# A change to a kernel

A Trainium2 kernel in raw Bass. Each change is traced through the code before it is run; then its result is given, and at the end why.

## The inputs

From the reference program:

~~~python
D_MODEL = 1024
BATCH = 1
SEQ = 256
DEPTH = 2
GRID_W = 64
CTX_LEN = 256
CONV_WIDTH = 3
D_CONV = 512
N_DIFF_HEADS = 4
DIFF_QK_DIM = 64
DIFF_V_DIM = 128
D_ATTN = N_DIFF_HEADS * DIFF_V_DIM
N_FOURIER_GROUPS = 8
FOURIER_GROUP = D_MODEL // N_FOURIER_GROUPS
D_FF = 4 * D_MODEL
Q_BLOCK = 128
ROPE_BASE = 10000.0
LN_EPS = 1e-6
SUBLN_EPS = 1e-5
DEEPNORM_ALPHA = (2.0 * DEPTH) ** 0.25
DEEPNORM_BETA = (8.0 * DEPTH) ** -0.25
N_EVEN = (DEPTH + 1) // 2
N_ODD = DEPTH // 2
COL_CONV = 3 * D_CONV
COL_Q = N_DIFF_HEADS * 2 * DIFF_QK_DIM
COL_K = N_DIFF_HEADS * 2 * DIFF_QK_DIM
COL_V = D_ATTN
Q0 = COL_CONV
K0 = Q0 + COL_Q
V0 = K0 + COL_K
D_IN = V0 + COL_V
N_MIXERS = 2
N_LAYERS_A = (DEPTH + 1) // 2
N_LAYERS_B = DEPTH // 2
FOX_HEADS = 16
FOX_HEAD_DIM = D_MODEL // FOX_HEADS
FOX_IN = 4 * D_MODEL + FOX_HEADS
RET_HEADS = 4
RET_QK_DIM = D_MODEL // RET_HEADS
RET_V_DIM = 2 * D_MODEL // RET_HEADS
RET_CHUNK = 128
N_GROUPS = 4
EXPERTS_PER_GROUP = 8
TOP_K = 2
EPS = 1e-6
def setup_inputs(seed=0):
    out = dict(first_inputs(seed))
    for name, value in second_inputs(seed + 1).items():
        if name != "x":
            out[name + "_2"] = value
    return out
def setup_inputs(seed=0):
    import zlib
    import numpy as np
    out = dict(_drawn_inputs(seed))
    spreads = {}
    factors = {'ada_b': 3.352,
     'lambda_qk': 6.393,
     'subln_g': 8.0,
     'ret_gn_gain_2': 5.215,
     'norm_mix_2': 3.089,
     'router_group_b_2': 5.549,
     'router_expert_b_2': 7.617,
     'norm_final_2': 2.88}
    for name, (base, spread) in spreads.items():
        noise = np.random.default_rng([zlib.crc32(name.encode()), seed]).standard_normal(out[name].shape)
        drawn = base * np.exp(spread * noise) if base else spread * noise
        out[name] = __import__('jax').numpy.asarray(drawn.astype(out[name].dtype))
    for name, factor in factors.items():
        out[name] = (out[name] * factor).astype(out[name].dtype)
    return out
~~~

## The kernel

This version passes the check below. Parts that the changes do not touch are left out, as marked.

~~~python
import math
from contextlib import ExitStack
import numpy as np
import concourse.bass as bass
from concourse import mybir
P = 128
D = 1024
KT = D // P
SEQ = 256
TT = SEQ // P
GRID_W = 64
DEPTH = 2
D_CONV = 512
N_DIFF = 4
DIFF_QK = 64
FF = 4 * D
FOX_HEADS = 16
FOX_DIM = D // FOX_HEADS
RET_HEADS = 4
RET_V_TILES = 4
E = 32
# ... lines 22 to 25 left out
PAIRS = E // 2
UNIT = 32
SHARES = (UNIT, 2 * UNIT, 3 * UNIT)
SLOTS = P // 2
FURTHER = SEQ // SLOTS - 1
ROUND_KEY = PAIRS * P
# ... lines 32 to 34 left out
CHUNK = 256
RING = 4
# ... lines 37 to 70 left out
for _name, _n in ([("vecs", 2), ("x", 4), ("ctx", 4), ("u", 1), ("ada_0", 4), ("u_var", 1), ("uc", 1), ("ada_1", 4),
# ... lines 72 to 74 left out
                   ("fox_norm", 1), ("forget", 1), ("fox_in", 32), ("fox_attn", 40), ("fox_out", 8),
                   ("moe_norm_0", 1), ("router_0", 2), ("hn_0", 4), ("combine_0", 4),
                   ("ret_norm", 1), ("ret_in", 48), ("ret_scores", 4), ("ret_pv", 8), ("gn_mean", 4), ("gn_var", 4),
                   ("ret_out", 8), ("moe_norm_1", 1), ("router_1", 2), ("hn_1", 4), ("combine_1", 4),
# ... lines 79 to 81 left out
def build(nc, A, out):
    f32, f32r, i32, u32 = mybir.dt.float32, mybir.dt.float32r, mybir.dt.int32, mybir.dt.uint32
    ALU, ACT, AX = mybir.AluOpType, mybir.ActivationFunctionType, mybir.AxisListType
    ds = bass.ds
    with ExitStack() as ctx:
# ... lines 87 to 91 left out
        def S(name):
            if name not in sems:
                sems[name] = ctx.enter_context(nc.semaphore(name))
            return sems[name]
        dense_w = sb("dense_w", [P, RING, KT, CHUNK])
        expert_w = sb("expert_w", [P, 6, KT * 512])
# ... lines 98 to 112 left out
        ew = expert_w[:, :, :].rearrange("p s n -> p (s n)")
        def K(name, n=None):
            at, w = CONSTS[name]
            return const[:, at:at + (n or w)]
        def part(t, at, *shape):
            n = int(np.prod(shape))
            v = t[:, at:at + n]
            if len(shape) == 2:
                return v.rearrange("p (a b) -> p a b", a=shape[0])
# ... lines 122 to 127 stand in the diff
        squares = part(wk, 4096, KT, SEQ)
        pd = part(wk, 6144, TT, 512)
        rstd = part(wk, 7168, SEQ)
        sub_rstd = [part(wk, 7424, SEQ), rstd]
        rope_a = part(wk, 7680, SEQ)
        rope_b = part(wk, 7936, SEQ)
# ... lines 134 to 137 left out
        x_tok = part(ew, 0, TT, D)
        ctx_tok = part(ew, 2048, TT, D)
        ctxT = part(ew, 4096, KT, SEQ)
        uc = part(ew, 6144, KT, SEQ)
        proj = part(ew, 8192, 16, SEQ)
        kraw = part(ew, 12288, 4, SEQ)
        qrot = [part(ew, 13312, 4, SEQ), part(wk, 10240, 4, SEQ)]
        kall = part(ew, 14336, 4, 512)
        v_all = part(ew, 16384, 4, 512)
        cat = part(ew, 18432, KT, SEQ)
        pdT = part(ew, 20480, 2, 4, SEQ)
        expd = part(ew, 22528, 2, 2, 512)
        dft_mid = part(ew, 16384, KT, TT, 256)
        spectrum = part(ew, 20480, KT, SEQ)
        def parts(name, place, at, shape):
            t = nc.alloc_sbuf_tensor_at(name, [P] + shape, f32r, offset=start_of[place] + 4 * at)
            return t[tuple(slice(None) for _ in range(len(shape) + 1))]
        w_high = parts("w_high", "expert_w", 0, [RING, KT * CHUNK])
        w_low = parts("w_low", "dense_w", 0, [RING, KT, CHUNK])
        hidden = part(ew, 8192, 32, SEQ)
        hidden_low = parts("hidden_low", "expert_w", 8192, [32, SEQ])
        hidden_high = parts("hidden_high", "expert_w", 16384, [32, SEQ])
        u_parts = {"mlp": (parts("u_high_mlp", "work", 4096, [KT, SEQ]), parts("u_low_mlp", "work", 0, [KT, SEQ])),
                   "second": (parts("u_high", "expert_w", 8192, [KT, SEQ]), parts("u_low", "expert_w", 10240, [KT, SEQ]))}
        fq = [part(ew, 12288, 8, SEQ), part(ew, 14336, 8, SEQ)]
        fk = [part(ew, 16384, 8, SEQ), part(ew, 18432, 8, SEQ)]
        PAD = [FOX_DIM, 0]
        fv = part(ew, 20480, TT, D)
        fgate = part(ew, 22528, KT, SEQ)
# ... lines 167 to 172 left out
        xg = part(wk, 2048, KT, P)
        xg_more = part(wk, 3072, KT, P)
# ... lines 175 to 194 left out
        rv = part(ew, 16384, TT, 2048)
        rqk = part(ew, 20480, 16, SEQ)
# ... lines 197 to 205 left out
        share = part(wk, 11200, 6, PAIRS)
        of_group = part(wk, 8704, TT * EPG, GROUPS)
        over = part(wk, 8768, 2 * PAIRS, 3)
# ... lines 209 to 212 left out
        rt = sb("rt", [P, 40])
        rel = sb("rel", [P, 2, TT])
        rel_more = sb("rel_more", [P, 2, TT])
        more_i = sb("more_i", [P, 3 * PAIRS], i32)
        zrow = sb("zrow", [P, E])
        onehot_g = sb("onehot_g", [P, TT, GROUPS])
# ... lines 219 to 225 stand in the diff
            return vec[:, at:at + 1]
        def mcol(l, at, c=0):
            return mod[:, l, at, c:c + 1]
        NORMS = ["u", "uc", "post1_0", "mod2_0", "post2_0", "mod1_1", "post1_1", "mod2_1", "post2_1"]
        ALL_NORMS = NORMS + ["fox_norm", "moe_norm_0", "ret_norm", "moe_norm_1", "final_norm"]
        def norm_affine(name):
# ... lines 232 to 267 left out
        DENSE = []
        n_rot = len(FIRST) // RING - 1
        kg = 0
        for name, w, rot, wide, tile in [
                ("mix", A["w_out_mix"][0], 1, 0, "mix"),
                ("w1_0", A["mlp_w1"][0], 4, 0, "w1_0"), ("w2_0", A["mlp_w2"][0], 4, 1, "w2_0"),
                ("fourier", A["w_out_fourier"][0], 1, 0, "fourier"),
                ("w1_1", A["mlp_w1"][1], 4, 0, "w1_1"), ("w2_1", A["mlp_w2"][1], 4, 1, "w2_1"),
                ("fox_in", A["fox_w_in_2"][0], 4, 0, "fox_in"), ("fox_out", A["fox_w_out_2"][0], 1, 0, "fox_out"),
                ("ret_in", A["ret_w_in_2"][0], 6, 0, "ret_in"), ("ret_out", A["ret_w_out_2"][0], 2, 1, "ret_out")]:
            DENSE.append(dict(name=name, w=w, rot=rot, wide=wide, tile=tile, rot0=n_rot, kg0=kg))
            n_rot += rot
            kg += 4 * (rot - 1) * wide
        DN = {m["name"]: m for m in DENSE}
        split0 = {}
        for m in DENSE:
            if m["name"] in ("w1_0", "w2_0", "w1_1", "w2_1", "fox_in", "ret_in"):
                split0[m["name"]] = 4 * sum(DN[n]["rot"] for n in split0)
        def wait_release(sp, m, i, j):
            last = isinstance(i, int) and i == m["rot"] - 1
            if m["wide"] and not last:
                sp.wait_ge(kgroup_used, m["kg0"] + 4 * i + j + 1)
            elif m["wide"]:
                sp.wait_ge(tile_ready, TILES[m["tile"]] + 2 * j + 2)
            else:
                sp.wait_ge(tile_ready, TILES[m["tile"]] + 8 * i + 2 * j + 2)
        def wait_chunk(pe, m, i, j):
            pe.wait_ge(dense_in[j], 16 * (m["rot0"] + i + 1))
        def split_high(act, name, i, j):
            wait_chunk(act, DN[name], i, j)
            nc.scalar.activation(w_high[:, j, :], dense_w[:, j].rearrange("p k n -> p (k n)"), ACT.Copy).then_inc(
                S("w_high_ready"), 1)
        def split_low(dve, name, i, j):
            dve.wait_ge(S("w_high_ready"), split0[name] + 4 * i + j + 1)
            flat = dense_w[:, j].rearrange("p k n -> p (k n)")
            nc.vector.tensor_tensor(w_low[:, j].rearrange("p k n -> p (k n)"), flat, w_high[:, j, :].bitcast(f32), ALU.subtract).then_inc(
                S("w_split"), 1)
        def ahead(name, after, i, j):
            i, j = i + (j + 2) // RING, (j + 2) % RING
            if isinstance(i, int) and i == DN[name]["rot"]:
                return (after, 0, j) if after else None
            return name, i, j
        def wait_first_release(sp, name, i, j):
            if name == "ada":
                sp.wait_ge(tile_ready, ada_tiles(i)[j // 2] + 1)
            elif i < 2:
                sp.wait_ge(tile_ready, in_tile(8 * i + 2 * j + 1) + 1)
            else:
                sp.wait_ge(tile_ready, kv_tile(4 * j + 3) + 1)
        block = ctx.enter_context(nc.Block())
        @block.sync
        def _(sp):
            def load_chunk(m, i, j):
                w = m["w"]
                if m["wide"]:
                    src = w[ds(i * D, D), j * CHUNK:(j + 1) * CHUNK]
                else:
                    src = w[:, ds(i * RING * CHUNK + j * CHUNK, CHUNK)]
                sp.dma_start(dense_w[:, j], src.rearrange("(k p) n -> p k n", p=P)).then_inc(dense_in[j], 16)
            def first_rotation(n):
                for j in range(RING):
                    if n:
                        wait_release(sp, DENSE[n - 1], DENSE[n - 1]["rot"] - 1, j)
                    load_chunk(DENSE[n], 0, j)
            def other_rotations(n):
                m = DENSE[n]
                if m["rot"] > 1:
                    with sp.Fori(1, m["rot"]) as i:
# ... lines 336 to 352 stand in the diff
            for at, (name, i, j) in enumerate(FIRST):
                w = {"ada": A["ada_w"][i // 6], "w_in": A["w_in"][0], "mix": A["w_out_mix"][0]}[name]
                if at >= RING:
                    wait_first_release(sp, *FIRST[at - RING])
                c0 = (i % 6) * RING * CHUNK + j * CHUNK
                sp.dma_start(dense_w[:, at % RING], w[:, c0:c0 + CHUNK].rearrange("(k p) n -> p k n", p=P)).then_inc(
                    dense_in[at % RING], 16)
            n_of = {m["name"]: n for n, m in enumerate(DENSE)}
            for name in ("w1_0", "w2_0", "fourier", "w1_1", "w2_1"):
                first_rotation(n_of[name])
                other_rotations(n_of[name])
            for name in ("fox_in", "fox_out"):
# ... lines 365 to 389 stand in the diff
                sp.wait_ge(S("out_act"), t + 1)
                sp.wait_ge(S("out_dve"), t + 1)
                sp.dma_start(out[0, t * P:(t + 1) * P, :], out_tok[:, t]).then_inc(S("out_stored"), 16)
            sp.wait_ge(S("out_stored"), 16 * TT)
        @block.tensor
        def _(pe):
            mm = nc.tensor.matmul
            ident = K("ident")
            def linear(name, tile, rot, rhs, at=0, hook=None, dyn=None):
                m = DN[name]
                def rotation(i):
                    for j in range(RING):
                        wait_chunk(pe, m, at + i, j)
                        for n in range(2):
                            t = tile + 2 * j + n
                            open_bank(pe, t, i)
                            for k in range(KT):
                                if hook is not None:
                                    hook(j, n, k)
                                last = mm(bank(t)[:, 0:SEQ], dense_w[:, j, k, n * P:(n + 1) * P], rhs[:, k, :],
                                          start=k == 0, stop=k == KT - 1)
                            last.then_inc(tile_ready, 1)
                if rot == 1:
                    rotation(0)
                else:
                    if hook is not None:
                        rotation(0)
                        hook = None
                        with pe.Fori(1, rot) as i:
                            rotation(i)
                    else:
                        with pe.Fori(0, rot) as i:
                            rotation(i)
            def token_major(name, tile, rot, at, lhs, tts):
                m = DN[name]
                def rotation(i):
                    for j in range(RING):
                        wait_chunk(pe, m, at + i, j)
                        for tt in range(tts):
                            t = tile + j * tts + tt
                            open_bank(pe, t, i)
                            for k in range(KT):
                                last = mm(bank(t)[:, 0:CHUNK], lhs[:, k, tt * P:(tt + 1) * P], dense_w[:, j, k, :],
                                          start=k == 0, stop=k == KT - 1)
                            last.then_inc(tile_ready, 1)
                if rot == 1:
                    rotation(0)
                else:
                    with pe.Fori(0, rot) as i:
                        rotation(i)
            def three(out, w_part, x_part, hook, start=True, stop=True, tokens_still=False):
                for p, (wp, xp) in enumerate(((0, 0), (1, 0), (0, 1))):
                    for k in range(KT):
# ... lines 443 to 445 left out
                        last = mm(out, x if tokens_still else w, w if tokens_still else x,
# ... lines 447 to 450 left out
            def linear_split(name, tile, rot, x, at=0, norm=None):
# ... lines 452 to 462 left out
                if norm:
                    rotation(0, norm)
                    with pe.Fori(1, rot) as i:
                        rotation(i, None)
                elif rot == 1:
                    rotation(0, None)
                else:
                    with pe.Fori(0, rot) as i:
                        rotation(i, None)
            def token_major_split(name, tile, rot, at, x):
# ... lines 473 to 481 left out
                if rot == 1:
                    rotation(0)
                else:
                    with pe.Fori(0, rot) as i:
                        rotation(i)
            def wide_split(name, tile, x, groups, ready):
                def group(g, start, stop):
                    for j in range(RING):
                        pe.wait_ge(S("w_split"), split0[name] + 4 * g + j + 1)
                        for n in range(2):
# ... lines 492 to 494 left out
                            def x_part(part, k):
# ... lines 496 to 498 left out
                                return x[part][:, ds(at, 1), :].rearrange("p a n -> p (a n)")
# ... lines 500 to 507 left out
                with pe.Fori(1, groups - 1) as g:
# ... lines 509 to 512 left out
            def wide(name, tile, rhs, groups, ready):
                m = DN[name]
                def group(g, start, stop):
                    for j in range(RING):
                        wait_chunk(pe, m, g, j)
                        for n in range(2):
# ... lines 519 to 521 left out
                            for k in range(KT):
                                at = g * KT + k
                                rh = rhs[:, at, :] if isinstance(at, int) else rhs[:, ds(at, 1), :].rearrange("p a n -> p (a n)")
# ... lines 525 to 574 left out
            mm(bank(t + 1)[:, 0:N_ROW], K("ones")[0:1, :], rows_in[0:1, :], start=True, stop=True).then_inc(tile_ready, 1)
# ... lines 576 to 597 left out
            def ada_fold(r, i=0):
                for q in range(2):
                    rows, t = ada_tiles(r)[q], ada_tiles(r)[2 + q]
                    open_bank(pe, t, 2 * i)
                    pe.wait_ge(evacuated[rows % BANKS], rows // BANKS + 1 + 2 * i)
# ... lines 603 to 639 left out
            for j in range(RING):
                at = FIRST.index(("w_in", 2, j))
                pe.wait_ge(dense_in[at % RING], 16 * (at // RING + 1))
                for x in range(4):
                    t = kv_tile(4 * j + x)
                    open_bank(pe, t)
                    for k in range(KT):
                        if j < 2:
                            n, src = x // 2, (u, uc)[x % 2]
                            last = mm(bank(t)[:, 0:SEQ], dense_w[:, at % RING, k, n * P:(n + 1) * P], src[:, k, :],
                                      start=k == 0, stop=k == KT - 1)
                        else:
                            src, tt = (u, uc)[x // 2], x % 2
# ... lines 653 to 659 left out
            for n in range(8):
# ... lines 661 to 666 left out
                src = proj[:, 12 + n, :] if n < 4 else kraw[:, n - 4, :]
                mm(bank(t)[:, 0:SEQ], K("swap"), src, start=True, stop=True).then_inc(tile_ready, 1)
# ... lines 669 to 673 left out
            for step in range(N_DIFF + 2):
# ... lines 675 to 700 left out
                if step >= 2:
# ... lines 702 to 705 left out
                    mm(bank(t)[:, 0:SEQ], K("mean_v"), sq_o[g % 2], start=True, stop=True).then_inc(tile_ready, 1)
# ... lines 707 to 721 left out
            for g in range(KT):
# ... lines 723 to 725 left out
                for tt in range(TT):
                    last = mm(bank(t)[:, tt * 256:(tt + 1) * 256], u[:, g, tt * P:(tt + 1) * P], dft[:, 0:2 * P],
                              start=True, stop=True)
                last.then_inc(tile_ready, 1)
            for g in range(KT):
# ... lines 731 to 733 left out
                for tt in range(TT):
                    for cs in range(2):
                        at = 2 * P + (2 * cs + tt) * SEQ
                        last = mm(bank(t)[:, 0:SEQ], dft_mid[:, g, tt, cs * P:(cs + 1) * P], dft[:, at:at + SEQ],
# ... lines 738 to 747 left out
            for k in range(KT):
                pe.wait_ge(S("fox_norm_out"), k + 1)
                last = mm(bank(t)[0:FOX_HEADS, 0:SEQ], forget_w[:, k, :], u[:, k, :], start=k == 0, stop=k == KT - 1)
# ... lines 751 to 761 left out
            for step in range(FOX_HEADS // 2 + 1):
                if step < FOX_HEADS // 2:
                    for a in range(2):
                        t = T1 + fox_tile(step, a)
                        open_bank(pe, t)
                        for qt, (c0, nk) in enumerate(((0, P), (P, SEQ))):
                            mm(bank(t)[:, c0:c0 + nk], fq[a][:, step, qt * P:(qt + 1) * P], fk[a][:, step, 0:nk],
                               start=True, stop=False)
                            last = mm(bank(t)[:, c0 + nk - P:c0 + nk], ident, K("causal"), start=False, stop=True)
                        last.then_inc(tile_ready, 1)
                if step >= 1:
# ... lines 773 to 784 left out
                    for kt, q0 in ((0, 0), (1, P)):
                        for a in range(2):
                            lo = a * FOX_DIM
                            c0 = (2 * g + a) * FOX_DIM
                            rows = fpT[:, a, 0:SEQ] if kt == 0 else fpT[:, a, SEQ:SEQ + P]
                            last = mm(bank(t)[lo:lo + FOX_DIM, q0:SEQ], fv[:, kt, c0:c0 + FOX_DIM], rows,
                                      start=kt == 0, stop=kt == 1)
                    last.then_inc(tile_ready, 1)
            linear("fox_out", TILES["fox_out"], 1, fgate,
                   hook=lambda j, n, k: wait_evac(pe, T1 + fox_tile(k, 4)) if j == 0 and n == 0 else None)
            def experts(l):
# ... lines 796 to 800 left out
                for tt in range(TT):
                    for k in range(KT):
                        last = mm(bank(t)[:, tt * NR:(tt + 1) * NR], u[:, k, tt * P:(tt + 1) * P], router_w[:, l, k, :],
# ... lines 804 to 816 left out
                mm(bank(t)[:, 0:E], K("before"), pick_e[:, 2, 0, :], start=True, stop=True)
                mm(bank(t)[:, E:2 * E], K("ones"), pick_e[:, 2, 0, :], start=True, stop=False)
                mm(bank(t)[:, E:2 * E], K("before"), pick_e[:, 2, 1, :], start=False, stop=True)
                mm(bank(t)[:, 2 * E:3 * E], K("ones"), pick_e[:, 2, 0, :], start=True, stop=False)
                mm(bank(t)[:, 2 * E:3 * E], K("ones"), pick_e[:, 2, 1, :], start=False, stop=True).then_inc(tile_ready, 1)
                A0 = TILES[f"combine_{l}"]
                total, free = [bank(A0 + q) for q in range(4)], [bank(A0 + 4 + q) for q in range(4)]
                for q in range(4):
                    open_bank(pe, A0 + q)
                    mm(total[q][:, :], ident, h[:, 2 * q:2 * q + 2, :].rearrange("p k n -> p (k n)"), start=True, stop=False)
# ... lines 827 to 831 left out
                def gather(source, done):
                    for k in range(KT):
                        for tt in range(TT):
                            last = mm(free[k // 4][:, (k % 4) * P:(k % 4 + 1) * P], hn_tok[:, tt, k * P:(k + 1) * P],
                                      source[:, tt, :], start=tt == 0, stop=tt == TT - 1)
                    last.then_inc(done, 1)
                def tiles_of(first):
# ... lines 839 to 848 stand in the diff
                    for tt in range(TT):
                        last = nc.tensor.transpose(free[3][:, tt * P:(tt + 1) * P], source[:, tt, :], ident)
                    last.then_inc(done, 1)
                def turn_hidden(done):
                    for f in range(4):
                        last = nc.tensor.transpose(free[2][:, f * P:(f + 1) * P], hid[:, f * P:(f + 1) * P], ident)
# ... lines 855 to 861 stand in the diff
                                last = mm(free[2 + half][cols, :], hidT[:, f, cols], expert_w[:, 4 + half, at:at + 512],
                                          start=f == 0, stop=f == 3)
                    return last
                def add_up(done):
                    for k in range(KT):
                        last = mm(total[k // 2][:, (k % 2) * SEQ:(k % 2 + 1) * SEQ], y_sb[:, k * P:(k + 1) * P],
                                  pick_wT.rearrange("p t n -> p (t n)"), start=False, stop=False)
                    last.then_inc(done, 1)
                for _ in range(WARM):
                    mm(free[3][:, 0:SEQ], ident, K("rope_cos"), start=True, stop=True)
# ... lines 872 to 879 stand in the diff
                    n_more = pe.value_load(more_i[0:1, ds(i, 1)], min_val=0, max_val=FURTHER)
                    first_rows = pe.value_load(more_i[0:1, ds(i + 2 * PAIRS, 1)], min_val=UNIT, max_val=P - UNIT)
                    with pe.If(n_more > 0):
                        before = pe.value_load(more_i[0:1, ds(i + PAIRS, 1)], min_val=0, max_val=2 * SEQ // SLOTS)
                        with pe.Fori(0, FURTHER) as r:
                            with pe.If(r < n_more):
                                c = before + r
                                tokens_there()
                                pe.wait_ge(S(f"more_pick_ready_{l}"), c + 1)
# ... lines 889 to 899 stand in the diff
                                turn_hidden(S(f"more_hidden_turned_{l}"))
                                pe.wait_ge(S(f"more_hidT_{l}"), c + 1)
                                pe.wait_ge(S(f"more_pick_wT_{l}"), c + 1)
                                down(16 * (n + 1)).then_inc(S(f"more_down_{l}"), 1)
                                pe.wait_ge(S(f"more_y_act_{l}"), c + 1)
                                pe.wait_ge(S(f"more_y_dve_{l}"), c + 1)
                                add_up(S(f"more_added_{l}"))
# ... lines 907 to 918 stand in the diff
                    turn_hidden(S("hidden_turned"))
                    pe.wait_ge(S("hidT_ready"), n + 1)
                    pe.wait_ge(S("pick_wT_ready"), n + 1)
                    for first in SHARES:
                        with pe.If(first_rows == first):
                            down(16 * (n + 1), first).then_inc(expert_used, 1)
                    pe.wait_ge(S("pick_ready"), (PAIRS + 1) * l + i + 2)
                    gather(pick, S("gathered"))
# ... lines 927 to 932 stand in the diff
                pe.wait_ge(S("xg_dve"), (PAIRS + 1) * (l + 1))
            experts(0)
            rms_norm("ret_norm")
            R = TILES["ret_in"]
            linear_split("ret_in", R, 2, u_parts["second"], norm="ret_norm")
            token_major_split("ret_in", R + 16, 2, 2, u_parts["second"])
            linear_split("ret_in", R + 32, 2, u_parts["second"], at=4)
            pe.wait_ge(S("rotated"), 2)
            for hd in range(RET_HEADS):
                t = TILES["ret_scores"] + hd
                open_bank(pe, t)
                for jt, (c0, i0, n) in enumerate(((0, 0, SEQ), (SEQ, P, P))):
                    for s in range(2):
                        last = mm(bank(t)[:, c0:c0 + n], rqk[:, 8 + 2 * hd + s, jt * P:(jt + 1) * P],
# ... lines 947 to 950 left out
            for n in range(8):
# ... lines 952 to 955 left out
                for s in range(2):
                    c0 = (2 * n + s) * P
                    mm(bank(t)[:, s * SEQ:(s + 1) * SEQ], rv[:, 0, c0:c0 + P], r_s[:, hd, 0:SEQ], start=True, stop=False)
                    last = mm(bank(t)[:, s * SEQ + P:(s + 1) * SEQ], rv[:, 1, c0:c0 + P], r_s[:, hd, SEQ:SEQ + P],
# ... lines 960 to 967 left out
            keep_warm(TILES["ret_out"], 2 * WARM)
            wide("ret_out", TILES["ret_out"], rgate, 2, lambda g: pe.wait_ge(S("ret_gated"), 8 * g + 8))
# ... lines 970 to 980 left out
        def _(act):
            fn = nc.scalar.activation
            def copy_out(t, dst, src, func=None, scale=1.0):
                wait_tile(act, t)
                return evac(fn(dst, src, func or ACT.Copy, scale=scale), t)
            def square(name, src, wait_piece):
                for p in range(4):
                    wait_piece(p)
                    fn(squares[:, 2 * p:2 * p + 2, :], src[:, 2 * p:2 * p + 2, :], ACT.Square).then_inc(S("squares"), 1)
            def deviation(dst, t, eps=0):
                wait_tile(act, t)
                at = CONSTS["eps"][0] + eps
                evac(fn(dst, bank(t)[:, 0:SEQ], ACT.Sqrt, bias=const[:, at:at + 1]), t)
# ... lines 994 to 1002 left out
            def ln_out(name, dst, done):
                scale, shift = norm_affine(name)
                for k in range(KT):
                    act.wait_ge(S("standardized"), KT * NORMS.index(name) + k + 1)
                    fn(dst[:, k, :], centered[:, k, :], ACT.Identity, scale=scale(k), bias=shift(k)).then_inc(S(done), 1)
            def layer_norm(name, dst, done=None):
                ln_squares(name)
                ln_out(name, dst, done or f"{name}_out")
# ... lines 1011 to 1023 left out
            act.dma_start(vrow1, A["vec1"]).then_inc(S("in_small"), 16)
            act.dma_start(vrow2[0:N_VEC2, :], A["vec2"]).then_inc(S("in_small"), 16)
            act.dma_start(rows_in[:, :], A["rows"]).then_inc(S("in_small"), 16)
            act.dma_start(dft, A["dft"]).then_inc(S("in_dft"), 16)
            for l in range(DEPTH):
                act.dma_start(router_w[:, l], A["router_w"][l].rearrange("(k p) n -> p k n", p=P)).then_inc(S("in_router"), 16)
            act.dma_start(forget_w[:, :, :], A["fox_w_in_2"][0, :, 4 * D:4 * D + FOX_HEADS].rearrange(
                "(k p) n -> p k n", p=P)).then_inc(S("in_forget"), 16)
            act.dma_start(forget_b[:, :], A["fox_b_f_2"].rearrange("a n -> n a")).then_inc(S("in_forget"), 16)
# ... lines 1033 to 1040 left out
            with act.Fori(0, 2) as i:
                for e in IN_ORDER:
                    if e[0] == "w":
                        t = in_tile(e[1])
                        act.wait_ge(tile_ready, t + 16 * i + 1)
                        evac(fn(proj[:, ds(8 * i + e[1], 1), :].rearrange("p a n -> p (a n)"), bank(t)[:, 0:SEQ], ACT.Copy), t)
# ... lines 1047 to 1136 left out
            for i in range(4):
                for j in range(RING):
                    if (i, j) >= (0, 2):
                        split_ahead("fox_in", None, i, j)
                    for n in (2 * j, 2 * j + 1):
                        t = F + 8 * i + n
                        if i < 2:
                            wait_tile(act, t)
                            for a in range(2):
                                rows = slice(a * FOX_DIM, (a + 1) * FOX_DIM)
# ... lines 1147 to 1173 left out
            def experts(l):
# ... lines 1175 to 1184 left out
                free = [bank(TILES[f"combine_{l}"] + 4 + q) for q in range(4)]
                def silu(done):
                    fn(sil, free[0][:, :], ACT.Silu).then_inc(done, 1)
                def take_xg(rows, done):
                    fn(rows[:, 0:4, :], free[0][:, :].rearrange("p (k n) -> p k n", k=4), ACT.Copy).then_inc(done, 1)
                def take_hidT(done):
                    fn(hidT, free[2][:, :].rearrange("p (f n) -> p f n", f=4), ACT.Copy).then_inc(done, 1)
                def take_y(done):
                    fn(y_sb[:, 0:512], free[2][:, :], ACT.Copy).then_inc(done, 1)
                act.wait_ge(S("gathered"), (PAIRS + 1) * l + 1)
                take_xg(xg, S("xg_act"))
                act.wait_ge(S(f"more_known_{l}"), 1)
                with act.Fori(0, PAIRS) as i:
                    n = PAIRS * l + i
                    n_more = act.value_load(more_i[0:1, ds(i, 1)], min_val=0, max_val=FURTHER)
                    with act.If(n_more > 0):
                        before = act.value_load(more_i[0:1, ds(i + PAIRS, 1)], min_val=0, max_val=2 * SEQ // SLOTS)
                        with act.Fori(0, FURTHER) as r:
                            with act.If(r < n_more):
# ... lines 1204 to 1206 left out
                                act.wait_ge(S(f"more_gate_{l}"), c + 1)
# ... lines 1208 to 1212 left out
                    act.wait_ge(expert_used, 3 * n + 1)
# ... lines 1214 to 1216 left out
                    act.wait_ge(expert_used, 3 * n + 3)
                    take_y(S("y_act"))
                    act.wait_ge(S("gathered"), (PAIRS + 1) * l + i + 2)
# ... lines 1220 to 1257 left out
        def _(dve):
# ... lines 1259 to 1280 left out
            def standardize(name, src, dst, between=None, idle=None):
# ... lines 1282 to 1296 left out
                for k in range(KT):
                    V.tensor_tensor(dst[:, k, :], centered[:, k, :], rstd, ALU.mult).then_inc(S("standardized"), 1)
            def scale_shift(name, src, dst, scale, shift):
                dve.wait_ge(S("standardized"), KT * NORMS.index(name) + KT)
                for k in range(KT):
                    V.tensor_scalar(dst[:, k, :], src[:, k, :], scale(k), shift(k), ALU.mult, ALU.add).then_inc(S(f"{name}_out"), 1)
# ... lines 1303 to 1359 left out
            for n in range(8):
# ... lines 1361 to 1368 left out
                if n < 4:
                    for c in range(2):
                        rows = slice(c * DIFF_QK, (c + 1) * DIFF_QK)
# ... lines 1372 to 1505 left out
            def experts(l):
# ... lines 1507 to 1561 left out
                place, held = (rt[:, b:b + 4].rearrange("p (c t) -> p c t", c=2) for b in (26, 30))
# ... lines 1563 to 1628 left out
                V.tensor_copy(more_i[:, 2 * PAIRS:3 * PAIRS], first_units).then_inc(S(f"more_known_{l}"), 1)
                dve.wait_ge(S(f"more_known_{l}"), 1)
                free = [bank(TILES[f"combine_{l}"] + 4 + q) for q in range(4)]
                def make_hidden(done):
                    V.tensor_tensor(hid, sil, free[1][:, :], ALU.mult).then_inc(done, 1)
                def take_xg(rows, done):
                    V.tensor_copy(rows[:, 4:8, :], free[1][:, :].rearrange("p (k n) -> p k n", k=4)).then_inc(done, 1)
                def take_pick_wT(done):
                    V.tensor_copy(pick_wT, free[3][:, 0:SEQ].rearrange("p (t n) -> p t n", t=TT)).then_inc(done, 1)
                def take_y(done):
                    V.tensor_copy(y_sb[:, 512:1024], free[3][:, :]).then_inc(done, 1)
                dve.wait_ge(S("gathered"), (PAIRS + 1) * l + 1)
                take_xg(xg, S("xg_dve"))
                loop_chain, more_chain = S(f"pick_chain_{l}"), S(f"more_chain_{l}")
                with dve.Fori(0, PAIRS) as i:
# ... lines 1644 to 1676 left out
                    dve.wait_ge(expert_used, 3 * n + 2)
# ... lines 1678 to 1682 left out
                    dve.wait_ge(expert_used, 3 * n + 3)
                    take_y(S("y_dve"))
                    dve.wait_ge(S("gathered"), (PAIRS + 1) * l + i + 2)
# ... lines 1686 to 1692 left out
            for n in range(8):
                wait_evac(dve, TILES["fox_out"] + n)
# ... lines 1695 to 1704 left out
            for qk in range(2):
# ... lines 1706 to 1708 left out
                dst = rqk[:, 8 * qk:8 * qk + 8, :].rearrange("p (a s) n -> p a s n", s=2)
# ... lines 1710 to 1716 left out
                V.tensor_tensor(dst[:, :, 1, :], dst[:, :, 1, :], tmp, ALU.add).then_inc(S("rotated"), 1)
# ... lines 1718 to 1742 left out
            for n in range(8):
                wait_evac(dve, TILES["ret_out"] + n)
# ... lines 1745 to 1751 left out
        def _(pool):
# ... lines 1753 to 1773 left out
            for a in range(2):
                for dst, src in ((fq[a][PAD[a]:PAD[a] + 1], cum), (fk[a][PAD[a] + 32:PAD[a] + 33], ncum)):
                    pool.dma_start(dst, src[a:FOX_HEADS:2, :]).then_inc(S("fox_bias_rows"), 16)
# ... lines 1777 to 1843 left out
def declare(nc, arrays):
    A = {k: nc.dram_tensor(f"in_{k}", v.shape, mybir.dt.from_np(v.dtype), kind="ExternalInput").ap()
         for k, v in arrays.items()}
    return A, nc.dram_tensor("out_0", (1, SEQ, D), mybir.dt.float32, kind="ExternalOutput").ap()
def kernel(**inputs):
# ... lines 1849 to 1852 left out
    A, out = declare(nc, arrays)
# ... lines 1854 to 1856 left out
~~~

## The check

Each version is built for the chip and then run in the instruction-level simulator with its race detector on. The run must end, and the outputs must be finite and agree with the reference within bounds. A version can fail by a data race, a semaphore race, a deadlock, NaN or inf, wrong values, a read of memory that it has not written, or a refusal by the build. The simulator fills memory that was never written with NaN and refuses most reads of bytes that still belong to an earlier tile.

## Change 1, to the kernel above

~~~diff
--- before.py
+++ after.py
@@ -122,6 +122,7 @@
             if len(shape) == 3:
                 return v.rearrange("p (a b c) -> p a b c", a=shape[0], b=shape[1])
             return v
+        gate_w = [ew[:, 0:2 * KT * 512], dense_w[:, :, :, :].rearrange("p j k n -> p (j k n)")]
         wk = work[:, :]
         resid = part(wk, 0, KT, SEQ)
         centered = part(wk, 2048, KT, SEQ)
@@ -219,7 +220,8 @@
         tile_ready = S("tile_ready")
         evacuated = [S(f"evacuated_{b}") for b in range(BANKS)]
         dense_in = [S(f"dense_in_{j}") for j in range(RING)]
-        expert_in = [S(f"expert_in_{j}") for j in range(6)]
+        gates_in = [S(f"gates_in_{j}") for j in range(2)]
+        expert_in = [S(f"expert_in_{j}") for j in range(4)]
         expert_used = S("expert_used")
         kgroup_used = S("kgroup_used")
         def vcol(at):
@@ -336,17 +338,25 @@
                         for j in range(RING):
                             wait_release(sp, m, i - 1, j)
                             load_chunk(m, i, j)
+            def load_gates(l, pair, place):
+                src = A["expert_w_gu_2"][l, ds(2 * pair, 2), :, 0:512].rearrange("a (k p) n -> p (a k) n", p=P)
+                sp.dma_start(gate_w[place].rearrange("p (k n) -> p k n", k=2 * KT), src).then_inc(gates_in[place], 16)
             def load_expert(l, pair, slot):
-                e, half = 2 * pair + slot % 2, slot // 2
-                if half < 2:
-                    src = A["expert_w_gu_2"][l, ds(e, 1), :, half * 512:(half + 1) * 512].rearrange(
+                if slot < 4:
+                    src = A["expert_w_gu_2"][l, ds(2 * pair + slot - 2, 1), :, 512:1024].rearrange(
                         "a (k p) n -> p (a k) n", p=P)
-                    dst = expert_w[:, slot].rearrange("p (k n) -> p k n", k=KT)
                 else:
-                    src = A["expert_w_down_2"][l, ds(2 * pair, 2), :, (slot % 2) * 512:(slot % 2 + 1) * 512].rearrange(
+                    src = A["expert_w_down_2"][l, ds(2 * pair, 2), :, (slot - 4) * 512:(slot - 3) * 512].rearrange(
                         "a (k p) n -> p (a k) n", p=P)
-                    dst = expert_w[:, slot].rearrange("p (k n) -> p k n", k=8)
-                sp.dma_start(dst, src).then_inc(expert_in[slot], 16)
+                sp.dma_start(expert_w[:, slot].rearrange("p (k n) -> p k n", k=8), src).then_inc(expert_in[slot - 2], 16)
+            def next_pair(l, pair, place, gates=True):
+                used = 3 * PAIRS * l + 3 * (pair - 1)
+                if gates:
+                    sp.wait_ge(expert_used, used + 1)
+                    load_gates(l, pair + 1, place)
+                for slot in range(2, 6):
+                    sp.wait_ge(expert_used, used + slot // 2 + 1)
+                    load_expert(l, pair, slot)
             sp.dma_start(const[:, :], A["consts"]).then_inc(S("in_const"), 16)
             sp.dma_start(x_tok, A["x"][0].rearrange("(t p) d -> p t d", p=P)).then_inc(S("in_x"), 16)
             sp.dma_start(ctx_tok, A["ctx"][0].rearrange("(t p) d -> p t d", p=P)).then_inc(S("in_ctx"), 16)
@@ -365,25 +375,30 @@
                 first_rotation(n_of[name])
                 other_rotations(n_of[name])
             wait_tile(sp, TILES["fox_in"] + 31)
-            for slot in range(3):
-                load_expert(0, 0, slot)
-            first_rotation(n_of["ret_in"])
+            load_gates(0, 0, 0)
+            load_expert(0, 0, 2)
             for l in range(DEPTH):
                 wait_tile(sp, TILES["fox_out"] + 7 if l == 0 else TILES["gn_var"] + 3)
                 for slot in (3, 4, 5) if l == 0 else (4, 5):
                     load_expert(l, 0, slot)
-                with sp.Fori(1, PAIRS) as i:
-                    for slot in range(6):
-                        sp.wait_ge(expert_used, 3 * PAIRS * l + 3 * (i - 1) + slot // 2 + 1)
-                        load_expert(l, i, slot)
+                m = DN["ret_out" if l else "fox_out"]
+                for j in range(RING):
+                    wait_release(sp, m, m["rot"] - 1, j)
+                load_gates(l, 1, 1)
+                with sp.Fori(0, PAIRS // 2 - 1) as p:
+                    for place in range(2):
+                        next_pair(l, 2 * p + 1 + place, place)
+                next_pair(l, PAIRS - 1, None, gates=False)
                 if l == 0:
+                    first_rotation(n_of["ret_in"])
                     other_rotations(n_of["ret_in"])
                     for q in range(4):
                         wait_evac(sp, TILES["combine_0"] + q)
                     sp.dma_start(decay, A["decay"].rearrange("p (a b) -> p a b", a=RET_HEADS)).then_inc(S("in_decay"), 16)
                     first_rotation(n_of["ret_out"])
                     wait_tile(sp, TILES["ret_in"] + 47)
-                    for slot in range(4):
+                    load_gates(1, 0, 0)
+                    for slot in (2, 3):
                         load_expert(1, 0, slot)
                     other_rotations(n_of["ret_out"])
             for t in range(TT):
@@ -839,10 +854,11 @@
                     if first == SLOTS:
                         return [(slice(0, SLOTS), 0), (slice(SLOTS, P), 1)]
                     return [(slice(at, at + UNIT), int(at >= first)) for at in range(0, P, UNIT)]
-                def project(half, rows, first=SLOTS):
+                def project(half, rows, gates=None, first=SLOTS):
                     for k in range(KT):
                         for cols, a in tiles_of(first):
-                            last = mm(free[half][cols, :], rows[:, k, cols], expert_w[:, 2 * half + a, k * 512:(k + 1) * 512],
+                            w = expert_w[:, 2 + a, k * 512:(k + 1) * 512] if half else gates[:, (a * KT + k) * 512:(a * KT + k + 1) * 512]
+                            last = mm(free[half][cols, :], rows[:, k, cols], w,
                                       start=k == 0, stop=k == KT - 1)
                     return last
                 def turn_pick(source, done):
@@ -855,7 +871,7 @@
                     last.then_inc(done, 1)
                 def down(loaded, first=SLOTS):
                     for half in range(2):
-                        pe.wait_ge(expert_in[4 + half], loaded)
+                        pe.wait_ge(expert_in[2 + half], loaded)
                         for f in range(4):
                             for cols, a in tiles_of(first):
                                 at = (4 * a + f) * 512
@@ -872,8 +888,9 @@
                 pe.wait_ge(S("pick_ready"), (PAIRS + 1) * l + 1)
                 gather(pick, S("gathered"))
                 pe.wait_ge(S(f"more_known_{l}"), 1)
-                with pe.Fori(0, PAIRS) as i:
+                def one_pair(i, place, gates_loaded):
                     n = PAIRS * l + i
+                    gates = gate_w[place]
                     def tokens_there():
                         pe.wait_ge(S("xg_act"), (PAIRS + 1) * l + i + 1)
                         pe.wait_ge(S("xg_dve"), (PAIRS + 1) * l + i + 1)
@@ -889,11 +906,10 @@
                                 gather(pick_more, S(f"more_gathered_{l}"))
                                 pe.wait_ge(S(f"more_xg_act_{l}"), c + 1)
                                 pe.wait_ge(S(f"more_xg_dve_{l}"), c + 1)
+                                pe.wait_ge(gates_in[place], gates_loaded)
+                                project(0, xg_more, gates).then_inc(S(f"more_gate_{l}"), 1)
                                 for a in range(2):
                                     pe.wait_ge(expert_in[a], 16 * (n + 1))
-                                project(0, xg_more).then_inc(S(f"more_gate_{l}"), 1)
-                                for a in range(2):
-                                    pe.wait_ge(expert_in[2 + a], 16 * (n + 1))
                                 project(1, xg_more).then_inc(S(f"more_up_{l}"), 1)
                                 turn_pick(pick_w_more, S(f"more_pick_turned_{l}"))
                                 pe.wait_ge(S(f"more_hidden_{l}"), c + 1)
@@ -907,12 +923,11 @@
                     for first in SHARES:
                         with pe.If(first_rows == first):
                             tokens_there()
+                            pe.wait_ge(gates_in[place], gates_loaded)
+                            project(0, xg, gates, first).then_inc(expert_used, 1)
                             for a in range(2):
                                 pe.wait_ge(expert_in[a], 16 * (n + 1))
-                            project(0, xg, first).then_inc(expert_used, 1)
-                            for a in range(2):
-                                pe.wait_ge(expert_in[2 + a], 16 * (n + 1))
-                            project(1, xg, first).then_inc(expert_used, 1)
+                            project(1, xg, first=first).then_inc(expert_used, 1)
                     pe.wait_ge(S("pick_w_ready"), (PAIRS + 1) * l + i + 1)
                     turn_pick(pick_w, S("pick_turned"))
                     pe.wait_ge(S("hidden_e"), n + 1)
@@ -927,6 +942,9 @@
                     pe.wait_ge(S("y_act"), n + 1)
                     pe.wait_ge(S("y_dve"), n + 1)
                     add_up(S("added"))
+                with pe.Fori(0, PAIRS // 2) as p:
+                    for place in range(2):
+                        one_pair(2 * p + place, place, 16 * (PAIRS // 2 * l + p + 1))
                 for q in range(4):
                     mm(total[q][:, 0:2], ident, zrow[:, 0:2], start=False, stop=True).then_inc(tile_ready, 1)
                 pe.wait_ge(S("xg_act"), (PAIRS + 1) * (l + 1))
~~~

### Trace

1. Hunks in order.
 - `gate_w`: two views. Place 0 is `ew[:, 0:8192]` (slots 0 and 1 of `expert_w`), place 1 is all of `dense_w`.
 - Semaphores: `gates_in[0..1]` are new, and `expert_in` shrinks from 6 to 4.
 - Sync helpers: `load_gates` writes one place. `load_expert` serves slots 2 to 5 and increments `expert_in[slot - 2]`. `next_pair` is new.
 - Sync program: layer prefetches use `load_gates`. `first_rotation(n_of["ret_in"])` moves from before the layer loop to after layer 0's pair loop. Place 1 is first filled after `wait_release` of `fox_out` or `ret_out`. The pair loop is 7 trips of two pairs plus a tail.
 - Tensor `project`: gate weights come from `gates`, up weights from slots 2 and 3.
 - `down`: waits on `expert_in[2 + half]`.
 - Pair body: becomes `one_pair(i, place, gates_loaded)`, run in 8 trips of two.

2. Shapes. `dense_w` is `[P, RING, KT, CHUNK]` = 4*8*256 = 8192 floats per partition. `2 * KT * 512` = 8192 as well. In `load_gates` the destination is split into k = 16 rows of 512. The source is 2 experts * 8 blocks = 16 rows of 512, and since an expert has 1024 rows of D = 8*128, the merge `(a k)` has a uniform stride. `project(0)` reads `gates[:, (a * KT + k) * 512 ...]`, which is expert a, block k. The layouts match. The operand is SBUF moving data 512 wide, at most one PSUM bank of output, as the PSUM page of the Trainium skill requires.

3. Up and down indices. Slot 2 loads expert `2 * pair`, slot 3 loads `2 * pair + 1`, columns 512:1024. `project(1)` reads `expert_w[:, 2 + a]`. Slots 4 and 5 take down columns 0:512 and 512:1024, 8 rows of 512 each. `down` reads `expert_w[:, 4 + half]` and waits on `expert_in[2 + half]`, incremented by slot 4 + half. The names agree.

4. Do the gate counts match? Layer 0: pair 0 goes into place 0 and pair 1 into place 1 before the loop. Trip p = 0: `next_pair(0, 1, 0)` loads gates of pair 2 into place 0, and `next_pair(0, 2, 1)` loads pair 3 into place 1. Trip p = 3: pairs 8 and 9. Trip p = 6: pairs 14 and 15. Each place gets 8 loads per layer. The tensor side waits for `16 * (8 * l + p + 1)`: for pair 0 it is 16, for pair 15 (p = 7) 128, for layer 1 pair 0 it is 144. The ninth load of place 0 is `load_gates(1, 0, 0)`. Counts close.

5. Can two loads of one place be in flight together on `gates_in[place]`? Pair 3's load waits `expert_used >= 3 * (2 - 1) + 1` = 4, reached by pair 1's gate matmuls, which follow `pe.wait_ge(gates_in[1], 16)`. So pair 1's load had reached its full count. The DMA page of the Trainium skill says only the full 16 means the data landed. The previous load is complete before the next is issued, and the reader of that place is also done. Extra rounds read the same gates before the main projection on the in-order tensor stream, so that release covers them too. Closed inside the loop.

6. Are slots 2 to 5 released properly? For pair i the waits are `3 * (i - 1) + 2` for slots 2 and 3, and `+ 3` for 4 and 5. Up projection of pair i-1 is increment 3(i-1)+2, down is 3(i-1)+3. For i = 1: 2, 2, 3, 3. For i = 15: 44, 44, 45, 45. `expert_in` counts are one per pair per slot, so `16 * (n + 1)` stays right: layer 0 pair 0 has slot 2 before the `fox_out` wait and slots 3, 4, 5 after it.

7. Entry to place 1. Layer 0: `m = DN["fox_out"]`, rot 1, not wide, so `wait_release` waits `TILES["fox_out"] + 2 * j + 2`, up to tile 7 finished. All dense reads of `fox_out` are done before `load_gates(0, 1, 1)`. Layer 1: `ret_out` is wide with rot 2, and i = 1 is last, so the wait is on `TILES["ret_out"] + 2 * j + 2`, the final tiles. Both close. The layer 1 wait is not circular: slots 2 and 3 of pair 0 precede it, and `ret_out`'s rotations are already issued.

8. Exit from place 1 in layer 0. Who reads `dense_w` last, and what holds back its next writer? Pair 15 has place 1, so the tensor engine runs `project(0, xg, gates, first).then_inc(expert_used, 1)` out of `dense_w`, bringing `expert_used` from 45 to 46.
 The sync program's last steps are trip p = 6, place 1: wait `3 * 13 + 1` = 40, then `load_gates(0, 15, 1)` into `dense_w`; its slot waits are 41, 41, 42, 42. Then `next_pair(l, PAIRS - 1, None, gates=False)`: waits 44, 44, 45, 45. The `gates=False` branch has no gate wait. The next line is `first_rotation(n_of["ret_in"])`.

9. Does `first_rotation` wait for those gates? It calls `wait_release(sp, DENSE[n - 1], ...)`, and `DENSE[n - 1]` is `fox_out`. That is a `tile_ready` wait met before the expert loop began. It then issues `load_chunk(m, 0, j)` into `dense_w[:, j]` for j = 0..3. The largest `expert_used` value sync has seen is 45, pair 14's down projection. Increment 46, pair 15's gate projection, is not awaited anywhere between.

10. Could something else order them? After increment 45 the tensor engine still has `gather(pick, S("gathered"))`, `y_act` and `y_dve` waits, `add_up`, then pair 15's `value_load`s, possible further rounds, `tokens_there()` and `gates_in[1] >= 128`, all before it reads `dense_w`. Sync waits for none of that. Queue position by itself gives nothing either: the DMA page says two DMAs through one queue are not ordered in completion. So the `ret_in` chunks are unordered with the tensor reads of those gates. In the previous placement `dense_w` was not read by the experts, so the old release sufficed; now the release names the wrong last reader.

11. Which way does it go in time? The four `ret_in` chunks are issued as soon as 45 is seen, while pair 15's projection has gather and add work ahead of it. The writes overlap or precede the matmul reads, so pair 15 would also multiply by `ret_in` weights, giving wrong values. The unordered accesses are met first, by the race detector.

12. Remaining places. `w_high` for `ret_in` lies in slots 0 and 1. Scalar's layer 0 `experts` waits `gathered` for its last pair, which comes after all gate matmuls; where its `ret_in` split stands is left out. `other_rotations` of `ret_in` wait on `ret_in` tiles, which the tensor engine produces after `experts(0)`, so they do not add an earlier hazard. `load_gates(1, 0, 0)` follows `wait_tile(sp, TILES["ret_in"] + 47)`, the same point as the old load of slots 0 and 1. In layer 1 nothing reloads `dense_w` after pair 15. `dense_in[j]` counts keep their order. No cycle of waits appears.

13. Weighing. Counts, layouts and in-loop releases hold. The fault is the layer 0 exit: `first_rotation(n_of["ret_in"])` writes `dense_w` after `expert_used >= 45` while pair 15's gates there are read until 46. No wait orders the pair on any schedule. Wrong values would follow but rank second. The forecast is a data race on `dense_w`.

Verdict before the run: it fails with a data race (chance of passing: 3 in 100).

### Result

The version failed with a data race.

~~~text
RaceCondition: Single-core race (core 0)
READ(dense_w) without proper synchronization with prior op WRITE(dense_w) that updates dense_in_0 to 624, but this READ only waited on dense_in_0 >= 608. The prior op is SDMA packets on HWDGE queue of SP (qSPDynamicHW) engines 0,1,2,3,4,5,6,7,8,9,10,11,12,13,14,15 (#235 on engine 0).
Prior Instruction I-600 :  SP DMACopy wait:S[tile_ready]>=336 out=[dt.float32@dense_w_set:[[8192, 128], [256, 8], [1, 256]]] in=[dt.float32@in_ret_w_in_2_set:[[6144, 128], [786432, 8], [1, 256]]] queue=qSPDynamicHW mode=Copy oob_is_err=True cce_op=AluOpType.bypass single_packet=False ant_dge_precooked=True  update:S[dense_in_0]+=16
Current Instruction I-6689 :  PE Matmult wait:S[gates_in_1]>=R[PE_tmp_6686] out=[dt.float32@bank1_set:[[512, 32], [1, 512]]] in=[dt.float32@dense_w_set:[[8192, 128], [1, 512]], dt.float32@work_set+2048:[[11776, 128], [1, 32]]] start_tensor_calc=True stop_tensor_calc=False tile_size=(128, 32) tile_position=(0, 0) 
  F
~~~

## Trying a fix

Step 9 found it: `wait:S[tile_ready]>=336` on I-600 is `fox_out`'s release, although pair 15 still uses `dense_w`. PE's I-6689 reads it unordered with the `dense_in_0` 624 write. The repair must make SP wait for `expert_used` 46 before layer 0's `ret_in` chunks.

~~~diff
--- before.py
+++ after.py
@@ -391,4 +391,5 @@
                 next_pair(l, PAIRS - 1, None, gates=False)
                 if l == 0:
+                    sp.wait_ge(expert_used, 3 * PAIRS - 2)
                     first_rotation(n_of["ret_in"])
                     other_rotations(n_of["ret_in"])
~~~

The added count is 3 * 16 - 2 = 46, reached by pair 15's gate projection. That projection follows `gates_in[1]` >= 128 and any further rounds, so both the gate load and its reads precede the chunks. The tensor engine needs no `ret_in` chunk to reach 46, so no cycle shows. The remaining risk is in the left-out `ret_in` splitting on the scalar and vector engines, which now meets later loads. A pass is likely. Chance of passing: 90 in 100.

The patched version passed the check.

The pass confirms that waiting for `expert_used` 46 orders the `ret_in` chunks behind pair 15's gate load and gate reads, in the simulator only, since the patched version was not run on a chip. The patch cures the fault. It gives up only the overlap of those four chunk loads with pair 15's gates, which was the race, and keeps the whole change. The printed lines show no other refill of `dense_w` that lacks such a wait.

## Why change 1 failed

The rule that decides the case comes from the code and the message: a refill has to wait for the buffer's last reader. The DMA page of the Trainium skill adds that being in one queue does not order a DMA's write behind an earlier DMA's write; a wait that follows the earlier DMA's full completion count does.

Before the change the expert gates lay in `expert_w`, and `fox_out` was the last reader of `dense_w` before `ret_in`, so its release was enough. A chip could multiply by `ret_in` weights (not run).

The trace in hindsight. The forecast was right, and steps 8 and 9 decided it. One detail of step 10 is loose: a further round of pair 15 would itself read `dense_w` through `project(0, xg_more, gates)`, so such rounds do not all come before the first read; the conclusion stands.

The first result confirms the unordered read of `dense_w`. The patched version orders the chunks behind pair 15's gate load as well, since increment 46 follows the `gates_in[1]` wait. Step 12 left open where the `ret_in` split stands; the patched version shows no fault there in the simulator.

To carry over. When a buffer gains a second user, check that every later refill waits for that user's last read; a loop that waits only before it reloads a buffer has no wait for the last load's readers, so the buffer's next owner needs a wait of its own. Here the wait that `gates=False` skips would be for 43, pair 14's gates in place 0, and would not have released `dense_w`.
